# Swapping the second and third expert blocks, with reordered weight prefetch and smaller reserves in the shared tile pool

A Trainium2 kernel in Tile, reviewed for correctness before it was run.

## The reference

~~~python
import jax, jax.numpy as jnp
from jax import lax
import numpy as np
D_MODEL = 1024
BATCH = 1
SEQ = 512
DEPTH = 2
N_HEADS = 8
N_KV_HEADS = 2
HEAD_DIM = 64
ATTN_WIDTH = N_HEADS * HEAD_DIM
KV_WIDTH = N_KV_HEADS * HEAD_DIM
WINDOW = 128
BLOCK = 128
ROPE_DIM = HEAD_DIM // 4
ROPE_THETA = 500000.0
CONV_WIDTH = D_MODEL - ATTN_WIDTH
CONV_K = 3
MIX_WIDTH = ATTN_WIDTH + CONV_WIDTH
IN_WIDTH = ATTN_WIDTH + 2 * KV_WIDTH + 3 * CONV_WIDTH
SPLITS = (ATTN_WIDTH, ATTN_WIDTH + KV_WIDTH, ATTN_WIDTH + 2 * KV_WIDTH,
          ATTN_WIDTH + 2 * KV_WIDTH + CONV_WIDTH, ATTN_WIDTH + 2 * KV_WIDTH + 2 * CONV_WIDTH)
N_EXPERT_GROUPS = 4
EXPERTS_PER_GROUP = 8
N_EXPERTS = N_EXPERT_GROUPS * EXPERTS_PER_GROUP
TOP_K = 2
D_EXPERT = 512
MOE_BLOCK = 256
EPS = 1e-6
NEG_INF = -1e30
kernel_name = "hymba_style_hybrid_encoder"
def rmsnorm(x, g):
    xf = x.astype(jnp.float32)
    y = xf * lax.rsqrt(jnp.mean(xf * xf, axis=-1, keepdims=True) + EPS)
    return (y * g.astype(jnp.float32)).astype(x.dtype)
def rope_tables(seq):
    pos = jnp.arange(seq, dtype=jnp.float32)
    inv_freq = ROPE_THETA ** (-jnp.arange(0, ROPE_DIM, 2, dtype=jnp.float32) / ROPE_DIM)
    ang = pos[:, None] * inv_freq[None, :]
    return jnp.cos(ang)[:, None, :], jnp.sin(ang)[:, None, :]
def partial_rope(x, cos, sin):
    half = ROPE_DIM // 2
    xf = x.astype(jnp.float32)
    x1, x2, rest = xf[..., :half], xf[..., half:ROPE_DIM], xf[..., ROPE_DIM:]
    out = jnp.concatenate([x1 * cos - x2 * sin, x2 * cos + x1 * sin, rest], axis=-1)
    return out.astype(x.dtype)
def windowed_gqa_with_sink(q, k, v, sink):
    b, s = q.shape[0], q.shape[1]
    nb = s // BLOCK
    grp = N_HEADS // N_KV_HEADS
    qb = q.reshape(b, nb, BLOCK, N_KV_HEADS, grp, HEAD_DIM)
    def band(t):
        tp = jnp.pad(t, ((0, 0), (BLOCK, BLOCK), (0, 0), (0, 0)))
        tp = tp.reshape(b, nb + 2, BLOCK, N_KV_HEADS, HEAD_DIM)
        return jnp.concatenate([tp[:, :-2], tp[:, 1:-1], tp[:, 2:]], axis=2)
    kb, vb = band(k), band(v)
    scores = jnp.einsum('bnqhgd,bnkhd->bnhgqk', qb, kb,
                        preferred_element_type=jnp.float32) * (HEAD_DIM ** -0.5)
    qi = jnp.arange(BLOCK)[:, None]
    kj = jnp.arange(3 * BLOCK)[None, :]
    k_pos = (jnp.arange(nb)[:, None, None] - 1) * BLOCK + kj
    mask = (jnp.abs(kj - BLOCK - qi) <= WINDOW) & (k_pos >= 0) & (k_pos < s)
    scores = jnp.where(mask[None, :, None, None], scores, NEG_INF)
    sink_col = jnp.broadcast_to(
        sink.astype(jnp.float32).reshape(N_KV_HEADS, grp)[None, None, :, :, None, None],
        scores.shape[:-1] + (1,))
    probs = jax.nn.softmax(jnp.concatenate([scores, sink_col], axis=-1), axis=-1)[..., :-1]
    out = jnp.einsum('bnhgqk,bnkhd->bnqhgd', probs.astype(v.dtype), vb)
    return out.reshape(b, s, ATTN_WIDTH)
def centred_short_conv(u, w):
    up = jnp.pad(u, ((0, 0), (1, 1), (0, 0)))
    return up[:, :-2] * w[0] + up[:, 1:-1] * w[1] + up[:, 2:] * w[2]
def hybrid_mixer(h, w_in, sink, conv_w, g_attn, g_conv, w_out, cos, sin):
    b, s, _ = h.shape
    proj = h @ w_in
    q, k, v, gate_b, gate_c, u = jnp.split(proj, SPLITS, axis=-1)
    q = partial_rope(q.reshape(b, s, N_HEADS, HEAD_DIM), cos, sin)
    k = partial_rope(k.reshape(b, s, N_KV_HEADS, HEAD_DIM), cos, sin)
    v = v.reshape(b, s, N_KV_HEADS, HEAD_DIM)
    y_attn = windowed_gqa_with_sink(q, k, v, sink)
    y_conv = gate_b * centred_short_conv(gate_c * u, conv_w)
    y = jnp.concatenate([rmsnorm(y_attn, g_attn), rmsnorm(y_conv, g_conv)], axis=-1)
    return y @ w_out
def hierarchical_moe(h, w_rg, b_rg, w_re, b_re, w_gate, w_up, w_down):
    b, s, d = h.shape
    t = b * s
    xf = h.reshape(t, d)
    group_logits = (xf @ w_rg).astype(jnp.float32) + b_rg.astype(jnp.float32)
    group_prob = jax.nn.softmax(group_logits, axis=-1)
    grp = jnp.argmax(group_logits, axis=-1)
    p_grp = jnp.take_along_axis(group_prob, grp[:, None], axis=-1)
    expert_logits = ((xf @ w_re).astype(jnp.float32) + b_re.astype(jnp.float32)
                     ).reshape(t, N_EXPERT_GROUPS, EXPERTS_PER_GROUP)
    in_group = jnp.take_along_axis(expert_logits, grp[:, None, None], axis=1)[:, 0]
    top_logit, top_local = lax.top_k(in_group, TOP_K)
    gates = p_grp * jax.nn.softmax(top_logit, axis=-1)
    experts = grp[:, None] * EXPERTS_PER_GROUP + top_local
    a = t * TOP_K
    flat_e = experts.reshape(a)
    flat_tok = jnp.arange(a, dtype=jnp.int32) // TOP_K
    flat_g = gates.reshape(a)
    order = jnp.argsort(flat_e)
    e_sorted, tok_sorted, g_sorted = flat_e[order], flat_tok[order], flat_g[order]
    counts = jnp.bincount(flat_e, length=N_EXPERTS)
    starts = jnp.cumsum(counts) - counts
    padded = (counts + MOE_BLOCK - 1) // MOE_BLOCK * MOE_BLOCK
    padded_end = jnp.cumsum(padded)
    dest = (padded_end - padded)[e_sorted] + jnp.arange(a) - starts[e_sorted]
    n_blocks = -(-a // MOE_BLOCK) + N_EXPERTS
    cap = n_blocks * MOE_BLOCK
    slot_tok = jnp.zeros((cap,), jnp.int32).at[dest].set(tok_sorted)
    block_expert = jnp.minimum(
        jnp.searchsorted(padded_end, jnp.arange(n_blocks) * MOE_BLOCK, side='right'),
        N_EXPERTS - 1)
    x_slots = xf[slot_tok].reshape(n_blocks, MOE_BLOCK, d)
    def expert_block(args):
        xb, e = args
        return (jax.nn.silu(xb @ w_gate[e]) * (xb @ w_up[e])) @ w_down[e]
    y_slots = lax.map(expert_block, (x_slots, block_expert)).reshape(cap, d)
    y_assign = y_slots[dest] * g_sorted[:, None].astype(h.dtype)
    y = jax.ops.segment_sum(y_assign, tok_sorted, num_segments=t)
    return y.reshape(b, s, d)
def setup_inputs(seed: int = 0) -> dict:
    key = jax.random.key(seed)
    ks = jax.random.split(key, 17)
    f32 = jnp.float32
    nrm = lambda k, shape, scale: jax.random.normal(k, shape, f32) * scale
    res_scale = (2.0 * DEPTH) ** -0.5
    return {
        "x": nrm(ks[0], (BATCH, SEQ, D_MODEL), 1.0),
        "norm_mix": 1.0 + nrm(ks[1], (DEPTH, D_MODEL), 0.02),
        "w_in": nrm(ks[2], (DEPTH, D_MODEL, IN_WIDTH), D_MODEL ** -0.5),
        "attn_sink": nrm(ks[3], (DEPTH, N_HEADS), 0.5),
        "conv_w": nrm(ks[4], (DEPTH, CONV_K, CONV_WIDTH), CONV_K ** -0.5),
        "norm_attn_out": 1.0 + nrm(ks[5], (DEPTH, ATTN_WIDTH), 0.02),
        "norm_conv_out": 1.0 + nrm(ks[6], (DEPTH, CONV_WIDTH), 0.02),
        "w_out": nrm(ks[7], (DEPTH, MIX_WIDTH, D_MODEL), MIX_WIDTH ** -0.5 * res_scale),
        "norm_ffn": 1.0 + nrm(ks[8], (DEPTH, D_MODEL), 0.02),
        "w_router_group": nrm(ks[9], (DEPTH, D_MODEL, N_EXPERT_GROUPS), D_MODEL ** -0.5),
        "b_router_group": nrm(ks[10], (DEPTH, N_EXPERT_GROUPS), 0.01),
        "w_router_expert": nrm(ks[11], (DEPTH, D_MODEL, N_EXPERTS), D_MODEL ** -0.5),
        "b_router_expert": nrm(ks[12], (DEPTH, N_EXPERTS), 0.01),
        "w_expert_gate": nrm(ks[13], (DEPTH, N_EXPERTS, D_MODEL, D_EXPERT), D_MODEL ** -0.5),
        "w_expert_up": nrm(ks[14], (DEPTH, N_EXPERTS, D_MODEL, D_EXPERT), D_MODEL ** -0.5),
        "w_expert_down": nrm(ks[15], (DEPTH, N_EXPERTS, D_EXPERT, D_MODEL), D_EXPERT ** -0.5 * res_scale),
        "norm_final": 1.0 + nrm(ks[16], (D_MODEL,), 0.02),
    }
def reference(x, norm_mix, w_in, attn_sink, conv_w, norm_attn_out, norm_conv_out, w_out,
              norm_ffn, w_router_group, b_router_group, w_router_expert, b_router_expert,
              w_expert_gate, w_expert_up, w_expert_down, norm_final):
    cos, sin = rope_tables(x.shape[1])
    for l in range(DEPTH):
        x = x + hybrid_mixer(rmsnorm(x, norm_mix[l]), w_in[l], attn_sink[l], conv_w[l],
                             norm_attn_out[l], norm_conv_out[l], w_out[l], cos, sin)
        x = x + hierarchical_moe(rmsnorm(x, norm_ffn[l]), w_router_group[l], b_router_group[l],
                                 w_router_expert[l], b_router_expert[l], w_expert_gate[l],
                                 w_expert_up[l], w_expert_down[l])
    return rmsnorm(x, norm_final)
_drawn_inputs = setup_inputs
def setup_inputs(seed=0):
    import zlib
    import numpy as np
    out = dict(_drawn_inputs(seed))
    spreads = {}
    factors = {'attn_sink': 8.0,
     'norm_attn_out': 3.4,
     'norm_conv_out': 3.776,
     'norm_ffn': 2.805,
     'b_router_group': 5.68,
     'b_router_expert': 5.755,
     'norm_final': 2.864}
    for name, (base, spread) in spreads.items():
        noise = np.random.default_rng([zlib.crc32(name.encode()), seed]).standard_normal(out[name].shape)
        drawn = base * np.exp(spread * noise) if base else spread * noise
        out[name] = __import__('jax').numpy.asarray(drawn.astype(out[name].dtype))
    for name, factor in factors.items():
        out[name] = (out[name] * factor).astype(out[name].dtype)
    return out
~~~

## The kernel before

This version passed the check below.

Parts that the change does not touch are left out, as marked.

~~~python
from contextlib import ExitStack
import numpy as np
import concourse.bass as bass
import concourse.tile as tile
from concourse import mybir
from concourse._compat import with_exitstack
F32 = mybir.dt.float32
F32R = mybir.dt.float32r
BF16 = mybir.dt.bfloat16
I32 = mybir.dt.int32
AF = mybir.ActivationFunctionType
OP = mybir.AluOpType
AX = mybir.AxisListType
P = 128
D = 1024
S = 512
NT = S // P
ND = D // P
DEPTH = 2
H = 8
HD = 64
E = 32
G = 4
EG = 8
DE = 512
NEG = -1e30
EPS = 1e-6
ROPE = 16
HALF = 8
FAR = 65536.0
PAIRS = [r + HALF if r < HALF else r - HALF if r < ROPE else r for r in range(32)]
STATIC = 4
BLOCKS = [
    [(0, 64), (1, 64)],
    [(2, 64), (3, 64)],
    [(19, 32), (20, 32), (21, 32), (22, 32)],
    [(8, 64), (9, 64)],
    [(5, 96), (29, 32)],
    [(16, 64), (23, 32), (24, 32)],
    [(10, 64), (11, 64)],
    [(17, 64), (25, 32), (26, 32)],
    [(4, 128)],
    [(6, 96), (30, 32)],
    [(12, 64), (13, 64)],
    [(7, 96), (31, 32)],
    [(14, 64), (15, 64)],
    [(18, 64), (27, 32), (28, 32)],
]
NBLK = len(BLOCKS)
RANK, BASE, SLOTS, OFF, FIRST = [], [], [], [], []
for _b, _blk in enumerate(BLOCKS):
    FIRST.append(len(RANK))
    _o = 0
    for _r, _c in _blk:
        RANK.append(_r)
        BASE.append(_b * P + _o)
        SLOTS.append(_c)
        OFF.append(_o)
        _o += _c
    assert _o == P
assert sorted(RANK) == list(range(E)) and min(SLOTS) == 32 and RANK[:STATIC] == list(range(STATIC))
GROUPS = [(0, 1), (2,), (3, 4), (5, 6), (7, 8), (9, 10), (11, 12), (13,)]
GROUP_OF = {b: j for j, g in enumerate(GROUPS) for b in g}
WHOLE = 3
SUMS = {3: [0], 4: [1, 2], 5: [3, 4]}
MAXB = 32
NROW = 3 + 2 * E
def tiles_of(off, n):
    out = []
    while n:
        w = 128 if n >= 128 else 64 if n >= 64 else 32
        out.append((off, w))
        off, n = off + w, n - w
    return out
_cols = {}
_n = 0
for _name, _w in (("id", P), ("tri", P), ("iota", S), ("tok", NT), ("base", 1), ("slots", 1), ("order", 1), ("below", E + 1),
                  ("force", E), ("first", E), ("rev", G), ("rank", 4), ("sel", 2 + E)):
    _cols[_name] = (_n, _n + _w)
    _n += _w
C_N = _n
M_N = 2 * S + 3 * P
def shape_constants():
    c = np.zeros((P, C_N), np.float32)
    def put(name, v):
        a, b = _cols[name]
        c[:len(v), a:b] = v
    ones = np.ones((P, 1), np.float32)
    put("id", np.eye(P))
    put("tri", np.arange(P)[:, None] < np.arange(P)[None, :])
    put("iota", ones * np.arange(S)[None, :])
    put("tok", np.arange(P)[:, None] + P * np.arange(NT)[None, :] + 1)
    for name, v in (("base", BASE), ("slots", SLOTS), ("order", np.arange(E))):
        put(name, np.array(v)[:, None])
    put("below", np.arange(E)[:, None] < np.arange(E + 1)[None, :])
    force = (E - 1 - np.arange(E)).astype(np.float32)
    force[:STATIC] = 2.0 ** (21 - np.arange(STATIC))
    put("force", ones * force[None, :])
    sel = np.zeros((NROW, 2 + E), np.float32)
    sel[0, 0] = sel[1, 1] = sel[2, 1] = 1.0
    for n in range(2):
        sel[3 + n * E:3 + n * E + E, 2:] = np.eye(E)
    put("sel", sel)
    put("first", np.eye(E)[:1].T * np.ones((1, E)))
    put("rev", ones * (G - np.arange(G))[None, :])
    a, _ = _cols["rank"]
    c[:E, a] = RANK
    c[:E, a + 1] = force
    c[:E, a + 2] = SLOTS
    m = np.zeros((P, M_N), np.float32)
    pos = np.arange(S, dtype=np.float32)
    inv = np.float32(500000.0) ** (-np.arange(0, ROPE, 2, dtype=np.float32) / np.float32(ROPE))
    ang = pos[:, None] * inv[None, :].astype(np.float32)
    cos, sin = np.cos(ang).astype(np.float32), np.sin(ang).astype(np.float32)
    m[:, :S] = 1.0
    for b in (0, HD):
        for d in range(HALF):
            for r, sign in ((b + d, -1.0), (b + d + HALF, 1.0)):
                m[r, :S] = cos[:, d]
                m[r, S:2 * S] = sign * sin[:, d]
    qi, kj = np.arange(P)[:, None], np.arange(3 * P)[None, :]
    m[:, 2 * S:2 * S + 3 * P] = np.where(np.abs(kj - P - qi) <= P, 0.0, NEG)
    return np.concatenate([c, m], axis=1)
OSPLIT = [(kh, n, kk) for kh in (1, 0) for n in range(2) for kk in range(2)]
STEP = "P P K P S s T0 e T1 t1 n P R t0 w P P V v P P"
LATE = 1
PIN_MOE = NBLK
PINNED = "TG"
HEAD = "c0 c1 c2 n0 n1 t0 n2 w0 t1 t2 c3 a0 n3 w1 t3 a1 b0 b1"
HEAD1 = "c0 c1 c2 n0 x0 n1 t0 w0 x1 c3 n2 t1 w1 n3 a0 t2 a1 t3 b0 b1"
AHEAD = [2, 3]
BANKS = [["DF", "AA", "CC", "DF"], ["DF", "AA", "BB", "CC"]]
R_ATT, R_CNV, R_W, R_F, R_L = 0, 4, 8, 20, 28
N4 = 42
N2 = 6
KEEP_MIX, KEEP_OUT, KEEP_ROUTE, KEEP_FIRST, KEEP_SECOND, KEEP_PARTS, KEEP_LATE, KEEP_MOE = 28, 27, 5, 6, 8, 18, 20, 15
class Engine:
    def __init__(self, tc, engine):
        self.tc, self.engine, self.pinned = tc, engine, False
    def __getattr__(self, name):
        fn = getattr(self.engine, name)
        return (lambda *args, **kw: self.tc.keep_in_program_order(fn(*args, **kw))) if self.pinned else fn
@with_exitstack
def trunk(ctx, tc, x_d, norm_mix, w_in, attn_sink, conv_w, norm_attn_out, norm_conv_out, w_out,
          norm_ffn, w_rg, b_rg, w_re, b_re, w_gate, w_up, w_down, norm_final, consts, out, overflow=True):
    nc = tc.nc
    V, A, T, GP = (Engine(tc, e) for e in (nc.vector, nc.scalar, nc.tensor, nc.gpsimd))
    ctx.enter_context(tc.manual_schedule(engines={mybir.EngineType.SP}))
    fix = ctx.enter_context(tc.tile_pool(name="fix", bufs=1))
    t4p = ctx.enter_context(tc.tile_pool(name="t4", bufs=N4))
    t2p = ctx.enter_context(tc.tile_pool(name="t2", bufs=N2))
    smp = ctx.enter_context(tc.tile_pool(name="sm", bufs=1))
    psp = ctx.enter_context(tc.tile_pool(name="ps", bufs=2, space=bass.MemoryType.PSUM))
    def t4(shape, dt=F32):
        return t4p.tile(list(shape), dt, name="t4", tag="t4")
    def t2(shape, dt=F32):
        return t2p.tile(list(shape), dt, name="t2", tag="t2")
    def ps(tag, shape=(P, 512)):
        return psp.tile(list(shape), F32, name=tag, tag=tag, bufs=1 if tag in "DF" else 2)
    def small(name, shape, dt=F32, bufs=1):
        return smp.tile(list(shape), dt, name=name, tag=name, bufs=bufs)
    def f(ap):
        return ap.bitcast(F32)
    todo = []
    live = {}
    mem = {"held": 0, "keep": KEEP_MIX, "routed": -1, "experts": False}
    expert_of = {}
    def rows(w, n):
        return w.rearrange("(k p) c -> p k c", p=P)
    def load(key, shape, src, gate=-1):
        todo.append((key, shape, src, gate))
    FT = [("k", 4), ("v", 5), (("q", 0), 0)]
    for c in range(4):
        FT += [(("u", c), 14 + c), (("c", c), 10 + c), (("b", c), 6 + c)]
        if c < 3:
            FT.append((("q", c + 1), c + 1))
    for l in range(DEPTH):
        load(("gm", l), (P, D), norm_mix[l][None, :].broadcast_to([P, D]))
        for n, (_, c) in enumerate(FT):
            load(("in", l, n), (P, ND, P), rows(w_in[l][:, c * P:(c + 1) * P], ND))
            if n == 0:
                load(("rope", l), (P, 2, S), consts[:, C_N:C_N + 2 * S].rearrange("p (a b) -> p a b", a=2))
                load(("mask", l), (P, 3 * P), consts[:, C_N + 2 * S:C_N + M_N])
        for kh in (1, 0):
            for n in range(2):
                for kk in range(2):
                    k0 = kh * 512 + kk * 256
                    load(("out", l, kh, n, kk), (P, 2, 512), rows(w_out[l][k0:k0 + 256, n * 512:(n + 1) * 512], 2))
        for blk in range(NBLK):
            os = range(FIRST[blk], FIRST[blk] + len(BLOCKS[blk]))
            part = [(kq, nm, w, o) for kq in range(4) for nm, w in (("g", w_gate), ("u", w_up)) for o in os]
            if blk:
                part.sort(key=lambda p: p[3] >= STATIC)
            for kq, nm, w, o in part:
                load((nm, l, o, kq), (P, 2, DE), (w, l, o, kq * 256, kq * 256 + 256), l if o >= STATIC else -1)
            for kq in range(4):
                for o in os:
                    load(("d", l, o, kq), (P, D), (w_down, l, o, kq * P, kq * P + P), l if o >= STATIC else -1)
    load(("gz",), (P, D), norm_final[None, :].broadcast_to([P, D]))
    todo.reverse()
    def expert(l, o):
        if (l, o) not in expert_of:
            expert_of[l, o] = nc.values_load(
                perm[l][o:o + 1, 0:1], engines=[mybir.EngineType.SP], min_val=0, max_val=E - 1,
                skip_runtime_bounds_check_because="a permutation of the experts' numbers")
        return expert_of[l, o]
    perm = {}
    def room(key):
        return max(mem["keep"], KEEP_MIX) if key[0] in ("gm", "in", "rope", "mask", "out") and mem["experts"] else mem["keep"]
    def pump(most=10 ** 6):
        while most and todo and mem["held"] < N4 - room(todo[-1][0]) and todo[-1][3] <= mem["routed"]:
            key, shape, src, _ = todo.pop()
            if isinstance(src, tuple):
                w, l, o, k0, k1 = src
                if o < STATIC:
                    src = w[l, o][k0:k1]
                else:
                    src = w[l][bass.ds(expert(l, o), 1), k0:k1, :].rearrange("o p f -> (o p) f")
                if len(shape) == 3:
                    src = src.rearrange("(p i) c -> p i c", i=2)
            t = t4(shape)
            nc.sync.dma_start(t, src)
            live[key] = t
            mem["held"] += 1
            most -= 1
    def keep(n):
        mem["keep"] = n
        pump()
    def done(key):
        del live[key]
        mem["held"] -= 1
        pump()
    fix.tile([P, 64], F32, name="gap")
    x = fix.tile([P, NT, D], F32, name="x")
    cst = fix.tile([P, C_N], F32, name="cst")
    npar = DEPTH * R_L
    par = t2([npar, P])
    sink = fix.tile([P, DEPTH, H], F32, name="sink")
    rb = fix.tile([P, DEPTH, G + E], F32, name="rb")
    wr = fix.tile([P, DEPTH, ND, G + E], F32, name="wr")
    def load_x(t):
        nc.sync.dma_start(x[:, t], x_d[0, t * P:(t + 1) * P, :])
    load_x(0)
    pump(1)
    nc.sync.dma_start(cst[:, :P], consts[:, :P])
    for t in range(1, NT):
        load_x(t)
    pump(6)
    nc.sync.dma_start(cst[:, P:], consts[:, P:C_N])
    gf = fix.tile([P, DEPTH, ND], F32, name="gf")
    for l in range(DEPTH):
        nc.sync.dma_start(gf[:, l].rearrange("p (c i) -> p c i", i=2), norm_ffn[l].rearrange("(c p i) -> p c i", p=P, i=2))
        b = l * R_L
        for src, o, n in ((norm_attn_out, R_ATT, 4), (norm_conv_out, R_CNV, 4), (norm_ffn, R_F, ND)):
            nc.sync.dma_start(par[b + o:b + o + n, :], src[l].rearrange("(r p) -> r p", p=P))
        nc.sync.dma_start(par[b + R_W:b + R_W + 12, :], conv_w[l].rearrange("t (r p) -> (t r) p", p=P))
    nc.sync.dma_start(sink, attn_sink[None].broadcast_to([P, DEPTH, H]))
    pump(6)
    nc.sync.dma_start(rb[:, :, :G], b_rg[None].broadcast_to([P, DEPTH, G]))
    nc.sync.dma_start(rb[:, :, G:], b_re[None].broadcast_to([P, DEPTH, E]))
    for l in range(DEPTH):
        nc.sync.dma_start(wr[:, l, :, :G], w_rg[l].rearrange("(k p) e -> p k e", p=P))
        nc.sync.dma_start(wr[:, l, :, G:], w_re[l].rearrange("(k p) e -> p k e", p=P))
    pump()
    def C(name):
        a, b = _cols[name]
        return cst[:, a:b]
    ident, iota = C("id"), C("iota")
    onesf = fix.tile([P, 1], F32, name="onesf")
    V.memset(onesf, 1.0 / 512)
    mhalf = fix.tile([P, 4], F32, name="mhalf")
    V.memset(mhalf, -0.5)
    onesb = fix.tile([P, P], BF16, name="onesb")
    V.memset(onesb, 1.0)
    manyb = fix.tile([P, E], BF16, name="manyb")
    V.memset(manyb, float(E))
    trib = fix.tile([P, P], BF16, name="trib")
    prm = fix.tile([P, npar], F32, name="prm")
    tr = fix.tile([P, NT, 2], F32, name="tr")
    def pin(*engines):
        for e in (V, A, T, GP):
            e.pinned = e in engines
    def late_parameters():
        was = [e for e in (V, A, T, GP) if e.pinned]
        pin(V, T)
        V.tensor_copy(trib, C("tri"))
# ... lines 287 to 305 left out
    def row_rstd(t, o=None):
        ss = small("ss", [P, 1], bufs=4)
        junk = t2([P, D], BF16)
        A.activation(junk, x[:, t], AF.Square, scale=D ** -0.5, accum_out=ss)
        return rstd_of(ss, small("rstd", [P, 1], bufs=8) if o is None else o)
    def halves_rstd(p):
        ss = small("ssh", [P, 2], bufs=4)
# ... lines 313 to 317 left out
        return o
    def split(src, scale, hi, lo, engine=V):
        if scale is None:
            A.activation(hi, src, AF.Copy)
            engine.tensor_sub(lo, src, f(hi))
        else:
            A.activation(hi, src, AF.Copy, scale=scale)
            V.scalar_tensor_tensor(lo, src, scale, f(hi), op0=OP.mult, op1=OP.subtract)
    def chunk(t, k):
        c = k // 2
        return x[:, t, c * 256:(c + 1) * 256].rearrange("p (q i) -> p i q", i=2)[:, k % 2]
    wsp = {}
    def wsplit(l, n):
        hi, lo = t4([P, ND, P], F32R), t4([P, ND, P], F32R)
        split(live["in", l, n], None, hi, lo, GP if n < 2 else V)
        wsp[n] = (hi, lo)
        done(("in", l, n))
    def mixer(l, before):
# ... lines 336 to 340 left out
        rs, hs, xq = {}, {}, {}
        def proj(n, p, k0, k1, s=slice(0, S)):
            hi, lo = wsp[n]
            for k in range(k0, k1):
                a, b = hhi[k // 2][:, k % 2, s], hlo[k // 2][:, k % 2, s]
                T.matmul(p[:, s], hi[:, k], a, start=k == 0, stop=False)
# ... lines 347 to 349 left out
        def stage(what, t):
            if what == "c":
                xq[t] = before(t)
                rs[t] = halves_rstd(xq[t]) if xq[t] else row_rstd(t)
            elif what == "x":
                for n in range(2):
                    if xq[t]:
                        A.activation(x[:, t, n * 512:(n + 1) * 512], xq[t][n], AF.Copy)
            elif what == "n" and xq[t]:
                hs[t] = t4([P, D])
                for n in range(2):
# ... lines 361 to 367 left out
            elif what in "ab":
# ... lines 369 to 371 left out
                proj(t, pp[t], 0, ND, slice(s * 256, s * 256 + 256))
            else:
                h = hs.pop(t)
                for kh in range(2):
# ... lines 376 to 391 left out
        SM, PT, Y = {}, {}, {}
# ... lines 393 to 426 left out
        def take(what, p):
            if what == "k":
                roped(p, 1.0, take_k)
            elif what == "v":
                a = t2([P, S])
                A.activation(a, p, AF.Copy)
                pend.append(lambda: take_v(a))
            elif what[0] == "q":
                roped(p, HD ** -0.5, lambda a: take_q(what[1], a))
            elif what[0] == "u":
                st["u"] = t2([P, S])
                A.activation(st["u"], p, AF.Copy)
            elif what[0] == "c":
# ... lines 440 to 446 left out
                V.scalar_tensor_tensor(v, cu[:, 2:S + 2], cw[:, 2, c:c + 1], v, op0=OP.mult, op1=OP.add)
            else:
                c = what[1]
                V.tensor_mul(yc[c // 2][:, c % 2], p, st["u"])
# ... lines 451 to 453 left out
        def sums(kind, c, y):
            n = 0 if kind == "c" else 1
            if c == 0:
                A.activation(sqs[:, n], y, AF.Square)
# ... lines 458 to 463 left out
            def rest():
                for t in range(NT):
                    T.matmul(ssp[:, n, t:t + 1], sqs[:, n, t * P:(t + 1) * P], onesf, start=n == 0 and t == 0,
                             stop=True, skip_group_check=True)
            pend.append(rest)
# ... lines 469 to 473 left out
        def span(i):
            return max(i - 1, 0), min(i + 1, NT - 1)
        def scores(u):
            j, i = u
            k0, k1 = span(i)
            w = (k1 - k0 + 1) * P
            nb = small("nb", [P, 4, 2], bufs=3)
            sm = t4([P, 2, 3 * P])
            sp = []
            for hf in range(2):
                s = ps("C")
                g, qs, ks = j // 2, slice(i * P, (i + 1) * P), slice(k0 * P, (k1 + 1) * P)
                T.matmul(s[:, :w], q[j][:, hf, qs], k2[:, g, ks], start=True, stop=False)
                T.matmul(s[:, :w], q[j][:, hf, qs], kl[:, g, ks], start=False, stop=True)
                sp.append(s)
            SM[u] = (sm, nb, sp)
        def greatest(u):
            j, i = u
            k0, k1 = span(i)
            w, m0 = (k1 - k0 + 1) * P, (k0 - i + 1) * P
            sm, nb, sp = SM[u]
            for hf in range(2):
# ... lines 496 to 500 left out
        def exps(u):
            k0, k1 = span(u[1])
            w = (k1 - k0 + 1) * P
            sm, nb, _ = SM[u]
            for hf in range(2):
# ... lines 506 to 508 left out
        def normalise(u):
            k0, k1 = span(u[1])
            w = (k1 - k0 + 1) * P
            sm, nb, _ = SM[u]
            V.tensor_add(nb[:, 2], nb[:, 2], nb[:, 3])
# ... lines 514 to 516 left out
        def turn(u, hf):
            k0, k1 = span(u[1])
            n = k1 - k0 + 1
            if hf == 0:
                PT[u] = t4([P, 2, 3 * P], F32R), t4([P, 2, 3 * P], F32R), {}
            w = PT[u][2][hf] = ps("B")
            transpose4(w, [SM[u][0][:, hf, b * P:(b + 1) * P] for b in range(n)])
        def turned(u, hf):
            k0, k1 = span(u[1])
            n = k1 - k0 + 1
            split(PT[u][2][hf][:, :n * P], None, *(m[:, hf, :n * P] for m in PT[u][:2]))
            if hf:
                del SM[u]
        def values(u):
            j, i = u
            k0, k1 = span(i)
            hi, lo, _ = PT.pop(u)
            y, g = ps("D", (P, 2, P)), j // 2
            Y[u] = y
            for b in range(k1 - k0 + 1):
                c = slice(b * P, (b + 1) * P)
                T.matmul(y, v2[:, k0 + b, g].rearrange("p a c -> p (a c)"), hi[:, :, c], start=b == 0, stop=False,
                         skip_group_check=True)
                T.matmul(y[:HD], v2[:, k0 + b, g, 0], lo[:, :, c], start=False, stop=b == k1 - k0, skip_group_check=True)
        def valued(u):
            j, i = u
# ... lines 543 to 554 left out
        def step(n, parts, ahead, before):
            a, b = units.get(n), units.get(n - 1)
            for what in STEP.split():
# ... lines 558 to 564 left out
                elif m == "w":
                    ahead()
                elif m in "Ssen" and a:
                    {"S": scores, "s": greatest, "e": exps, "n": normalise}[m](a)
                elif m in "Tt" and b:
                    {"T": turn, "t": turned}[m](b, int(what[1]))
                elif m in "Vv" and b:
                    {"V": values, "v": valued}[m](b)
        wo, rr_of, yhi, ylo = {}, {}, {}, {}
# ... lines 574 to 579 left out
        def osplit(kh, n, kk):
# ... lines 581 to 583 left out
            done(("out", l, kh, n, kk))
        nf = len(FT)
        PINS = [dict(T=T, V=V, A=A, G=GP)[c] for c in PINNED]
        pin(*PINS)
        def last():
            pass
        for n in range(nf):
            p = pp[n] if n in pp else ps("A")
            def ahead():
                if n + 2 < nf:
                    pin(*(PINS if n >= 2 else [V, A, T]))
                    wsplit(l, n + 2)
                    pin(*PINS)
                else:
                    osplit(*OSPLIT[n + 2 - nf])
                if l == 0 and n == 2:
                    late_parameters()
                if l == 0 and n == 10:
                    router_weights()
            def part(k):
                if n not in pp:
                    proj(n, p, k, k + 1)
                if n == nf - 1 and k > 4:
                    ysplit(1, k - 5)
            step(n, [lambda k=k: part(k) for k in range(ND)], ahead, last)
            def last(n=n, p=p):
                take(FT[n][0], p)
                del wsp[n]
        done(("rope", l))
        keep(KEEP_OUT)
        last()
        ysplit(1, 3)
        def out_part(kh, n, t, rr):
            p = ps("A")
            s = slice(t * P, (t + 1) * P)
            def part(k0, k1):
                for k in range(k0, k1):
                    hi, lo = wo[kh, n, k // 2]
                    yh, yl = (m[kh, k // 2][:, k % 2, s] for m in (yhi, ylo))
                    T.matmul(p, yh, hi[:, k % 2], start=k == 0, stop=False)
                    T.matmul(p, yh, lo[:, k % 2], start=False, stop=False)
                    T.matmul(p, yl, hi[:, k % 2], start=False, stop=k == 3)
                if k1 == 4:
                    xs = x[:, t, n * 512:(n + 1) * 512]
                    V.scalar_tensor_tensor(xs, p, rr()[:, t:t + 1], xs, op0=OP.mult, op1=OP.add)
            return part
        def out_group(*a):
            out_part(*a)(0, 4)
        groups = [(1, n, t) for n in range(2) for t in range(NT)]
        for n in range(nf, nf + 4):
            parts = []
            for _ in range(2):
                part = out_part(*groups.pop(0), lambda: half_rstd(0))
                parts += [lambda k=k, part=part: part(k, k + 1) for k in range(4)]
            step(n, parts, lambda: osplit(*OSPLIT[n + 2 - nf]), lambda: ysplit(0, n - nf) if n < nf + 3 else None)
        done(("mask", l))
        pin()
# ... lines 641 to 647 left out
        for t in range(e):
            out_group(0, 0, t, ra)
            if t:
# ... lines 651 to 655 left out
                rt.ranks(t - 1)
                for kh in range(2 if t - 1 < e - 2 else 0):
                    rt.gather(t - 1, kh)
            out_group(0, 1, t, ra)
            rt.mean(t)
        pin(T, A, GP)
        part = out_part(0, 0, e, ra)
        part(0, 2)
        for kh in range(2):
            rt.turn(e - 1, kh)
            rt.taken(e - 1, kh)
        part(2, 4)
        pin(T, A, GP, V)
        for kh in range(2):
            rt.logits(e - 1, kh)
        part = out_part(0, 1, e, ra)
        part(0, 2)
        rt.turn(e, 0)
        rt.taken(e, 0)
        rt.choose(e - 1)
        rt.mean(e, 0)
        part(2, 4)
        rt.gather(e - 2, 0)
        rt.mean(e, 1)
        rt.turn(e, 1)
        rt.taken(e, 1, V)
        keep(KEEP_ROUTE)
        rt.logits(e, 0)
        rt.ranks(e - 1)
# ... lines 685 to 694 left out
    def router(l):
        L = small("L", [P, NT, G + E])
# ... lines 697 to 702 left out
        rev, io32 = C("rev"), iota[:, :E]
        n0 = len(BLOCKS[0])
        far = small("far", [P, NT, n0])
        oh = t4([P, NT, P])
# ... lines 707 to 709 left out
        class rt:
# ... lines 711 to 724 left out
            def taken(t, kh, engine=A):
                xt[t, kh] = t2([P, 4, P])
                p = xp.pop((t, kh)).rearrange("p (k t) -> p k t", k=4)
                if engine is A:
                    A.activation(xt[t, kh], p, AF.Copy)
                else:
                    V.tensor_copy(xt[t, kh], p)
            def logits(t, kh):
# ... lines 733 to 735 left out
                for k in range(4):
                    T.matmul(lg[0][:, t], w[:, k], wr[:, l, kh * 4 + k], start=t == 0 and kh == 0 and k == 0,
                             stop=kh == 1 and k == 3, skip_group_check=True)
            def choose(t):
                V.scalar_tensor_tensor(L[:, t], lg[0][:, t], tr[:, t, 1:2], rb[:, l], op0=OP.mult, op1=OP.add)
# ... lines 741 to 752 left out
            def ranks(t):
# ... lines 754 to 757 left out
                for e in range(n0):
                    V.tensor_scalar(oh[:, t, OFF[e]:OFF[e] + SLOTS[e]], iota[:, :SLOTS[e]], rk[:, t, e:e + 1],
                                    far[:, t, e:e + 1], op0=OP.subtract, op1=OP.is_equal)
                V.tensor_scalar(oh2[:, t], io32, i8[:, t, 1:2], None, op0=OP.is_equal)
            def gather(t, kh):
                if t == 0:
                    pg[kh] = ps("FC"[kh], (P, 4, P))
                for k in range(4):
                    T.matmul(pg[kh][:, k], chunk(t, kh * 4 + k), oh[:, t], start=t == 0 and k == 0,
                             stop=t == NT - 1, skip_group_check=True)
            st = dict(ranks=ranks, gather=gather, pg=pg, L=L, v=v, oh1=oh1, oh2=oh2, wk=wk, me=me, ge=ge, rks=rks, gt=gt, ab=ab, m8=m8, oh=oh, rk=rk)
        return rt
    def counts(q):
# ... lines 771 to 775 left out
        for t in range(NT):
            T.matmul(kc[:E, 0:1], ab[:, t], manyb[:, 0:1], start=False, stop=t == NT - 1)
        T.matmul(kr[:E], C("first")[:E], C("force")[:E], start=True, stop=False)
        for t in range(NT):
            T.matmul(kr[:E], manyb, ab[:, t], start=False, stop=t == NT - 1)
        q.update(kc=kc, kr=kr)
    def order(l, q):
# ... lines 783 to 797 left out
        perm[l] = pm
        mem["routed"] = l
        q.update(sc=sc, mt=mt)
    def route(l, q):
# ... lines 802 to 817 left out
    def gates(q):
# ... lines 819 to 835 left out
        for n, oh in ((0, q["oh1"]), (1, q["oh2"])):
            V.tensor_tensor(wk, oh, ob, op=OP.mult)
            V.tensor_reduce(col(18 + n), wk, axis=AX.X, op=OP.add)
            V.tensor_tensor(wk, io32, v[:, 18 + n, :, None].to_broadcast([P, NT, E]), op=OP.is_equal)
            V.tensor_tensor(gt if n == 0 else wk, wk, v[:, 10 + n, :, None].to_broadcast([P, NT, E]), op=OP.mult)
        V.tensor_add(gt, gt, wk)
        return gt
# ... lines 843 to 858 left out
    def places(q, nbb):
# ... lines 860 to 880 left out
        V.tensor_reduce(et, eb, axis=AX.X, op=OP.add)
        V.tensor_scalar(et, et, float(E - 1), None, op0=OP.min)
        ni = small("ni", [1, 4], I32)
        V.tensor_copy(ni[:, 0:1], bs[0:1, E:E + 1])
        return et, ni
    def spill(l, q, et, nblk):
# ... lines 887 to 892 left out
        with tc.If(nblk > 0), tc.For_i(0, nblk, 1):
# ... lines 894 to 917 left out
            for n in range(2):
                p = ps("B")
                for t in range(NT):
                    for i in range(2):
                        T.matmul(p, oh[:, t], xs[t][i][:, n * 4:(n + 1) * 4].rearrange("p c q -> p (c q)"),
                                 start=t == 0 and i == 0, stop=t == NT - 1 and i == 1)
                V.tensor_copy(hr[:, n * 512:(n + 1) * 512], p)
            so = small("so", [P, 2])
# ... lines 926 to 934 left out
            for c in range(ND // 2):
                for n, (src, p) in enumerate(((w_gate, pg), (w_up, pu))):
                    w = wbuf[2 * (c % 2) + n].rearrange("p (i f) -> p i f", i=2)
                    nc.sync.dma_start(w, src[l][bass.ds(ev, 1), c * 256:(c + 1) * 256, :].rearrange(
                        "o (p i) f -> (o p) i f", i=2))
                    for i in range(2):
# ... lines 941 to 950 left out
            for c in range(4):
                w = wbuf[c]
                nc.sync.dma_start(w, w_down[l][bass.ds(ev, 1), c * P:(c + 1) * P, :].rearrange("o p f -> (o p) f"))
                for n in range(2):
                    T.matmul(py[n], at[:, c], w[:, n * 512:(n + 1) * 512], start=c == 0, stop=c == 3)
# ... lines 956 to 969 left out
    def moe(l, before):
# ... lines 971 to 973 left out
        def onehot(j):
            b, w = GROUPS[j][0], len(GROUPS[j]) * P
            sq = small("sq", [P, 2, NT], bufs=2)
            GP.tensor_scalar(sq, q["v"][:, 16:18, :], -float(b * P), None, op0=OP.add)
# ... lines 978 to 1001 left out
        def gather(j, c):
            b, w = GROUPS[j][0], len(GROUPS[j]) * P
            if c % 4 == 0:
                hg.setdefault(b, []).append(t4([P, 4, 2 * P]))
            p = ps("B", (P, 2, 2 * P))
            for cc in range(2):
                for t in range(NT):
                    for i in range(2):
                        T.matmul(p[:, cc, :w], q["xs"][t][i][:, c + cc], ohq[j][:, t, :w], start=t == 0 and i == 0,
                                 stop=t == NT - 1 and i == 1)
            for cc in range(2):
                A.activation(hg[b][c // 4][:, c % 4 + cc, :w], p[:, cc, :w], AF.Copy, scale=g_ffn[:, c + cc:c + cc + 1])
# ... lines 1014 to 1024 left out
        def rows_of(j):
            w = len(GROUPS[j]) * P
            p = ps("B", (P, 2 * P))
            for t in range(NT):
# ... lines 1029 to 1031 left out
        def slots(j):
            m = len(GROUPS[j])
            p = ps("B", (P, 2, 2 + E))
            for n in range(m):
# ... lines 1036 to 1038 left out
            for n, b in enumerate(GROUPS[j]):
                tg[b] = g[:, n]
                for o in range(FIRST[b], FIRST[b] + len(BLOCKS[b])):
                    for s, w in tiles_of(OFF[o], SLOTS[o]):
                        V.tensor_copy(g[s:s + w, n, 2:3], p[s:s + w, n, 2 + o:3 + o])
        def block(b, between):
            os = range(FIRST[b], FIRST[b] + len(BLOCKS[b]))
            w = min(SLOTS[o] & -SLOTS[o] for o in os)
            pieces = [(o, s, w) for o in os for s in range(OFF[o], OFF[o] + SLOTS[o], w)]
            pg, pu = ps("A"), ps("A")
            for kq in range(4):
                for nm, p in (("g", pg), ("u", pu)):
                    for k in range(2):
                        for o, s, w in pieces:
                            T.matmul(p[s:s + w], hidden(b, kq * 2 + k)[:, s:s + w], live[nm, l, o, kq][:, k],
                                     start=kq == 0 and k == 0, stop=kq == 3 and k == 1)
                    for o in os:
                        done((nm, l, o, kq))
                between.get(kq, lambda: None)()
            if b < WHOLE:
                del hg[b]
            elif b == GROUPS[GROUP_OF[b]][-1]:
                del hg[GROUPS[GROUP_OF[b]][0]]
            a = t2([P, DE])
            rs = tg[b][:, 1:2]
            A.activation(a, pg, AF.Silu, scale=rs)
            V.scalar_tensor_tensor(a, pu, rs, a, op0=OP.mult, op1=OP.mult)
            between.get("a", lambda: None)()
            p = ps("B")
            transpose4(p, [a[:, c * P:(c + 1) * P] for c in range(4)])
            at = t2([P, 4, P])
            A.activation(at, p.rearrange("p (c t) -> p c t", c=4), AF.Copy)
            between.get("t", lambda: None)()
            between.get("y", lambda: None)()
            py = [ps("C"), ps("C")]
            for c in range(4):
# ... lines 1075 to 1114 left out
        pin(T)
        keep(KEEP_FIRST)
        def rest():
            route(l, q)
            onehot(0)
            st["gt"] = gates(q)
            table()
        def first():
            gather1(1, 0, 2)
            rows_of(0)
            gather1(1, 2, 4)
            slots(0)
        def both(*what):
            return lambda: [fn() for fn in what]
        def all_parts():
            mem["keep"] = KEEP_PARTS
            for t in range(NT):
                parts(t)
        for b in range(NBLK):
# ... lines 1134 to 1141 left out
            late = SUMS.get(b, [b - 1])
            c = [lambda t=t: [combine(n, t) for n in late] for t in range(NT)]
            j = GROUP_OF[b] + 1
            if b == 0:
                mem["experts"] = True
                btw = {0: lambda: order(l, q), 1: rest, 3: first, "a": lambda: gather1(1, 4, ND)}
            elif b == 1:
                mem["keep"] = KEEP_SECOND
                btw = {1: lambda: onehot(1), "a": both(lambda: rows_of(1), lambda: gather1(2, 0, 4)),
                       "t": both(lambda: slots(1), lambda: gather1(2, 4, ND))}
            elif b == 2:
                ga = [lambda k=k: gather(j, k) for k in range(0, ND, 2)]
                btw = {0: lambda: onehot(j), 2: all_parts, "a": both(lambda: rows_of(j), ga[0], ga[1]),
                       "t": both(ga[2], lambda: slots(j), ga[3])}
            elif b == NBLK - 1:
                mem["keep"] = KEEP_MOE
                btw = {0: both(c[0], c[1]), 1: both(c[2], c[3]), "a": lambda: spill(l, q, *over),
                       "t": lambda: [begin(t) for t in range(AHEAD[l])]}
                if not overflow:
                    del btw["a"]
            elif b % 2:
                mem["keep"] = KEEP_LATE if b == 3 else KEEP_MOE
                ga = [lambda k=k: gather(j, k) for k in (0, 2)]
                btw = {1: lambda: onehot(j), "a": both(c[0], ga[0], c[1]), "t": both(c[2], ga[1], c[3])}
            else:
                ga = [lambda k=k: gather(j, k) for k in (4, 6)]
                btw = {"a": both(lambda: rows_of(j), c[0], ga[0], c[1]), "t": both(c[2], lambda: slots(j), ga[1], c[3])}
            pin(*((T,) if b < PIN_MOE else ()))
            if b == NBLK - 2:
                mem["keep"] = KEEP_MOE + 6
            block(b, btw)
        pin()
        mem["keep"] = KEEP_MIX if l < DEPTH - 1 else KEEP_MOE
        mem["experts"] = False
        return lambda t: finish(t) if l == DEPTH - 1 or t < AHEAD[l] else combine(NBLK - 1, t, BANKS[l][t])
    def nothing(t):
        pass
# ... lines 1179 to 1194 left out
_INS = ["x", "norm_mix", "w_in", "attn_sink", "conv_w", "norm_attn_out", "norm_conv_out", "w_out", "norm_ffn",
        "w_router_group", "b_router_group", "w_router_expert", "b_router_expert", "w_expert_gate", "w_expert_up",
        "w_expert_down", "norm_final"]
_OUTS = [((1, S, D), "float32")]
def build(shapes, **kw):
# ... lines 1200 to 1202 left out
    for name in _INS + ["consts"]:
        args.append(nc.dram_tensor(f"in_{name}_dram", shapes[f"in_{name}_dram"], F32, kind="ExternalInput").ap())
    for i, (shape, dtype) in enumerate(_OUTS):
        args.append(nc.dram_tensor(f"out_{i}_dram", shape, mybir.dt.from_np(np.dtype(dtype)), kind="ExternalOutput").ap())
# ... lines 1207 to 1217 left out
~~~

## The change

The change runs the block of four small routed experts (ranks 19 to 22) second and the block of fixed experts 2 and 3 third. Fourteen of the fixed block's weight loads need no routing result, so they move ahead of the routed block's loads and fill the DMA queue while the router still works. Whether an expert is fixed is now decided by `RANK[o] < STATIC` instead of by its position. The reserves `KEEP_ROUTE` and `KEEP_FIRST` shrink to 4 so that block 0's 24 weight tiles and the 14 early ones fit in the 42-slot pool together; `KEEP_SECOND` shrinks from 8 to 7.

~~~diff
--- before.py
+++ after.py
@@ -31,10 +31,10 @@
 PAIRS = [r + HALF if r < HALF else r - HALF if r < ROPE else r for r in range(32)]
 STATIC = 4
 BLOCKS = [
     [(0, 64), (1, 64)],
+    [(19, 32), (20, 32), (21, 32), (22, 32)],
     [(2, 64), (3, 64)],
-    [(19, 32), (20, 32), (21, 32), (22, 32)],
     [(8, 64), (9, 64)],
     [(5, 96), (29, 32)],
     [(16, 64), (23, 32), (24, 32)],
     [(10, 64), (11, 64)],
@@ -57,9 +57,9 @@
         SLOTS.append(_c)
         OFF.append(_o)
         _o += _c
     assert _o == P
-assert sorted(RANK) == list(range(E)) and min(SLOTS) == 32 and RANK[:STATIC] == list(range(STATIC))
+assert sorted(RANK) == list(range(E)) and min(SLOTS) == 32
 GROUPS = [(0, 1), (2,), (3, 4), (5, 6), (7, 8), (9, 10), (11, 12), (13,)]
 GROUP_OF = {b: j for j, g in enumerate(GROUPS) for b in g}
 WHOLE = 3
 SUMS = {3: [0], 4: [1, 2], 5: [3, 4]}
@@ -131,10 +131,11 @@
 AHEAD = [2, 3]
 BANKS = [["DF", "AA", "CC", "DF"], ["DF", "AA", "BB", "CC"]]
 R_ATT, R_CNV, R_W, R_F, R_L = 0, 4, 8, 20, 28
 N4 = 42
+AHEAD_OF = 14
 N2 = 6
-KEEP_MIX, KEEP_OUT, KEEP_ROUTE, KEEP_FIRST, KEEP_SECOND, KEEP_PARTS, KEEP_LATE, KEEP_MOE = 28, 27, 5, 6, 8, 18, 20, 15
+KEEP_MIX, KEEP_OUT, KEEP_ROUTE, KEEP_FIRST, KEEP_SECOND, KEEP_PARTS, KEEP_LATE, KEEP_MOE = 28, 27, 4, 4, 7, 18, 20, 15
 class Engine:
     def __init__(self, tc, engine):
         self.tc, self.engine, self.pinned = tc, engine, False
     def __getattr__(self, name):
@@ -188,15 +189,18 @@
                     load(("out", l, kh, n, kk), (P, 2, 512), rows(w_out[l][k0:k0 + 256, n * 512:(n + 1) * 512], 2))
         for blk in range(NBLK):
             os = range(FIRST[blk], FIRST[blk] + len(BLOCKS[blk]))
             part = [(kq, nm, w, o) for kq in range(4) for nm, w in (("g", w_gate), ("u", w_up)) for o in os]
-            if blk:
-                part.sort(key=lambda p: p[3] >= STATIC)
+            first = len(todo)
             for kq, nm, w, o in part:
-                load((nm, l, o, kq), (P, 2, DE), (w, l, o, kq * 256, kq * 256 + 256), l if o >= STATIC else -1)
+                load((nm, l, o, kq), (P, 2, DE), (w, l, o, kq * 256, kq * 256 + 256), l if RANK[o] >= STATIC else -1)
             for kq in range(4):
                 for o in os:
-                    load(("d", l, o, kq), (P, D), (w_down, l, o, kq * P, kq * P + P), l if o >= STATIC else -1)
+                    load(("d", l, o, kq), (P, D), (w_down, l, o, kq * P, kq * P + P), l if RANK[o] >= STATIC else -1)
+            if blk == 1:
+                routed = first
+            if blk == 2:
+                todo[routed:] = todo[first:first + AHEAD_OF] + todo[routed:first] + todo[first + AHEAD_OF:]
     load(("gz",), (P, D), norm_final[None, :].broadcast_to([P, D]))
     todo.reverse()
     def expert(l, o):
         if (l, o) not in expert_of:
@@ -211,10 +215,10 @@
         while most and todo and mem["held"] < N4 - room(todo[-1][0]) and todo[-1][3] <= mem["routed"]:
             key, shape, src, _ = todo.pop()
             if isinstance(src, tuple):
                 w, l, o, k0, k1 = src
-                if o < STATIC:
-                    src = w[l, o][k0:k1]
+                if RANK[o] < STATIC:
+                    src = w[l, RANK[o]][k0:k1]
                 else:
                     src = w[l][bass.ds(expert(l, o), 1), k0:k1, :].rearrange("o p f -> (o p) f")
                 if len(shape) == 3:
                     src = src.rearrange("(p i) c -> p i c", i=2)
~~~

## The check

The check is the build for the chip, then a run in the instruction-level simulator with its race detector on. The run must end, and the outputs must be finite and agree with the reference within bounds. The ways it can end:

A. it passes
B. a data race: two accesses to the same memory (SBUF, PSUM or DRAM) that nothing orders, a PSUM bank conflict among them
C. a semaphore race: a wait that different increments can meet, or an increment or clear that is not ordered with a wait and can change what the wait sees
D. deadlock or hang: instructions wait on each other for ever, whether the build finds the cycle, the simulator stops, or the run times out
E. NaN or inf turns up in an output or on the way
F. wrong values: finite, but they differ from the reference by more than the check allows
G. a read of memory that was never written or still holds another tile's data, or an access out of bounds
H. the build refuses the kernel: no space, an operand or instruction that the hardware rules do not allow, or a check of the builder such as low-precision accumulation
I. the chip stops the program with an error

## The review, before the run

**Indices.** Positions are now block 0: o=0,1; block 1: o=2..5 (ranks 19–22); block 2: o=6,7 (ranks 2,3). `force` pins ranks 0–3 to experts 0–3, so `w[l, RANK[o]]` reads the right expert. `BASE`, `SLOTS`, `OFF` and the `rank` columns are rebuilt from `BLOCKS`. The early gather (`for e in range(n0)`) touches only block 0, which is unchanged. Safe as far as shown.

**Removed sort.** Before, no block after block 0 mixed fixed and routed positions, so the sort did nothing. Safe.

**Shapes.** `pieces` at 0/32/64/96 and `tiles_of` handled this four-expert block before, as block 2. Safe.

**Gate and SP order.** Block 0 (24) and 14 loads of block 2 have gate -1. Block 1's loads wait for `mem["routed"] = l`, set in `order` after kq=0. Everything `order` needs lies earlier on SP. Safe.

**Missing keys in `live`.**
- Block 0: 38 held, then 24 releases bring 24 loads of block 1, leaving 14+24.
- Block 1 (cap 42-7=35): kq0 brings 5 loads, and each later kq brings 8. All of kq3 and the d tiles arrive before use.
- The rest of block 2 and 11 tiles of block 3 arrive by the end of block 1.

No KeyError.

**Slots in blocks 0 and 1.** With 38 held there are 4 slots for the one-hot, the next hidden tile and block 0's output. That is tight but plausible. Block 1 at 35 held looks fine.

**Slots in block 2: least trust.** `KEEP_SECOND` stays in force until `all_parts` runs after kq=2.
- Before: cap 34, and block 2 had four experts. kq=3 releases 8 tiles after `all_parts`, leaving 26 held and 16 slots for others.
- Now: cap 35, and block 2 has two experts. kq=3 releases only 4, leaving 31 held (8 d tiles and 23 of block 3) and 11 slots for others. `KEEP_PARTS` stops new loads but frees nothing.

T is pinned. Before the d matmuls it must run `rows_of(2)`, four `gather(2, …)` calls, the transposes and `slots(2)`. The t4 tiles those need are:
- `xs[t][i]`, all 4×2, since each gather loops over every t and i. The table's hi/lo rows beside a single token row reaching 512 point to F32R one-hots rather than bf16, so the parts are probably 4 KiB each: 8 slots.
- `ohq[2]`, [P, 4, 256]: 1.
- `hg[3]`, two tiles. The evacuations of `gather(2,0)` and `gather(2,2)` write the first, those of `gather(2,4)` and `gather(2,6)` the second: 2.
- The outputs of blocks 0 and 1. `SUMS` combines them only in blocks 3 and 4, and the rest of SBUF has little room for 4 KiB tiles: at least 2.

That makes 13 against 11. The old order had 26+13=39 of 42; the new one needs 44.

The remaining releases are all behind T. The d tiles need `py`, block 3's weights need block 3, and blocks 0 and 1 need their combines. T itself waits, at the latest, for B buffers whose evacuation into `hg[3]` has no slot. First writes follow code order, so these tiles cannot overtake the block 3 loads. That is a cycle. `KEEP_MOE = 15` agrees with 8 parts, 4 hidden tiles, a one-hot and 2 outputs.

**What could clear it.** `parts` and the output tiles lie in omitted lines. If the parts were bf16 packed into four tiles, the need would be 9 and everything would fit.

**Races, numerics.** Semaphores come from the framework. Arithmetic per expert is unchanged, and PSUM tags and banks are untouched.

Chances: A 0.32, B 0.01, C 0.01, D 0.58, E 0.01, F 0.03, G 0.01, H 0.03, I 0.00.

Forecast: D

## The result

The version deadlocked.

~~~text
DeadlockException: Deadlock detected!
Tile jc_11428 (needed by I-11429, InstMemset from kernel.py::895) is waiting for a slot of tag 'jc' (without tag= or offset=, a tile's tag is its name) of pool 'sm' (bufs=1); all of that tag's slots are held by jc_5637.
Tile sq_4197 (needed by I-4198, InstTensorScalarPtr from kernel.py::981) is waiting for a slot of tag 'sq' (without tag= or offset=, a tile's tag is its name) of pool 'sm' (bufs=2); all of that tag's slots are held by sq_3102, sq_3654.
Tile t4_2918 (needed by I-2920, InstTensorTensor from kernel.py::1004) is waiting for a slot of tag 't4' (without tag= or offset=, a tile's tag is its name) of pool 't4' (bufs=42); all of that tag's slots are held by t4_1901, t4_2557, t4_2558, t4_2694, t4_2696, t4_2698, t4_2778, t4_2780, t4_2782, t4_2784, t4_2794, t4_2799, t4_2804, t4_2806, t4_2816, t4_2818, t4_2820, t4_2822, t4_2832, t4_2834, t4_2836, t4_2838, t4_2840, t4_2841, t4_2854, t4_2856, t4_2862, t4_2864, t4_2868, t4_2881, t4_2883, t4_2889, t4_2891, t4_2897, t4_2899, t4_2905, t4_2907, t4_2909, t4_2910, t4_2913, t4_2914, t4_2917.
If the tiles on a line above must be live at the same time, raise bufs= for their tag or give some of them another tag.
  line 1218, in kernel: nc = build({k: a.shape for k, a in arrays.items()})
  line 1211, in build: with tile.TileContext(nc, schedule_with_timeline_sim=True) as tc:
~~~

## The repair

A later version passed the same check. Against the failing version:

~~~diff
--- before.py
+++ after.py
@@ -26,20 +26,20 @@
 NEG = -1e30
 EPS = 1e-6
 ROPE = 16
 HALF = 8
 FAR = 65536.0
 PAIRS = [r + HALF if r < HALF else r - HALF if r < ROPE else r for r in range(32)]
 STATIC = 4
 BLOCKS = [
     [(0, 64), (1, 64)],
+    [(2, 64), (3, 64)],
     [(19, 32), (20, 32), (21, 32), (22, 32)],
-    [(2, 64), (3, 64)],
     [(8, 64), (9, 64)],
     [(5, 96), (29, 32)],
     [(16, 64), (23, 32), (24, 32)],
     [(10, 64), (11, 64)],
     [(17, 64), (25, 32), (26, 32)],
     [(4, 128)],
     [(6, 96), (30, 32)],
     [(12, 64), (13, 64)],
     [(7, 96), (31, 32)],
@@ -52,19 +52,19 @@
     FIRST.append(len(RANK))
     _o = 0
     for _r, _c in _blk:
         RANK.append(_r)
         BASE.append(_b * P + _o)
         SLOTS.append(_c)
         OFF.append(_o)
         _o += _c
     assert _o == P
-assert sorted(RANK) == list(range(E)) and min(SLOTS) == 32
+assert sorted(RANK) == list(range(E)) and min(SLOTS) == 32 and RANK[:STATIC] == list(range(STATIC))
 GROUPS = [(0, 1), (2,), (3, 4), (5, 6), (7, 8), (9, 10), (11, 12), (13,)]
 GROUP_OF = {b: j for j, g in enumerate(GROUPS) for b in g}
 WHOLE = 3
 SUMS = {3: [0], 4: [1, 2], 5: [3, 4]}
 MAXB = 32
 NROW = 3 + 2 * E
 def tiles_of(off, n):
     out = []
     while n:
@@ -126,19 +126,18 @@
 LATE = 1
 PIN_MOE = NBLK
 PINNED = "TG"
 HEAD = "c0 c1 c2 n0 n1 t0 n2 w0 t1 t2 c3 a0 n3 w1 t3 a1 b0 b1"
 HEAD1 = "c0 c1 c2 n0 x0 n1 t0 w0 x1 c3 n2 t1 w1 n3 a0 t2 a1 t3 b0 b1"
 AHEAD = [2, 3]
 BANKS = [["DF", "AA", "CC", "DF"], ["DF", "AA", "BB", "CC"]]
 R_ATT, R_CNV, R_W, R_F, R_L = 0, 4, 8, 20, 28
 N4 = 42
-AHEAD_OF = 14
 N2 = 6
 KEEP_MIX, KEEP_OUT, KEEP_ROUTE, KEEP_FIRST, KEEP_SECOND, KEEP_PARTS, KEEP_LATE, KEEP_MOE = 28, 27, 4, 4, 7, 18, 20, 15
 class Engine:
     def __init__(self, tc, engine):
         self.tc, self.engine, self.pinned = tc, engine, False
     def __getattr__(self, name):
         fn = getattr(self.engine, name)
         return (lambda *args, **kw: self.tc.keep_in_program_order(fn(*args, **kw))) if self.pinned else fn
 @with_exitstack
@@ -184,46 +183,43 @@
                 load(("mask", l), (P, 3 * P), consts[:, C_N + 2 * S:C_N + M_N])
         for kh in (1, 0):
             for n in range(2):
                 for kk in range(2):
                     k0 = kh * 512 + kk * 256
                     load(("out", l, kh, n, kk), (P, 2, 512), rows(w_out[l][k0:k0 + 256, n * 512:(n + 1) * 512], 2))
         for blk in range(NBLK):
             os = range(FIRST[blk], FIRST[blk] + len(BLOCKS[blk]))
             part = [(kq, nm, w, o) for kq in range(4) for nm, w in (("g", w_gate), ("u", w_up)) for o in os]
-            first = len(todo)
+            if blk:
+                part.sort(key=lambda p: p[3] >= STATIC)
             for kq, nm, w, o in part:
-                load((nm, l, o, kq), (P, 2, DE), (w, l, o, kq * 256, kq * 256 + 256), l if RANK[o] >= STATIC else -1)
+                load((nm, l, o, kq), (P, 2, DE), (w, l, o, kq * 256, kq * 256 + 256), l if o >= STATIC else -1)
             for kq in range(4):
                 for o in os:
-                    load(("d", l, o, kq), (P, D), (w_down, l, o, kq * P, kq * P + P), l if RANK[o] >= STATIC else -1)
-            if blk == 1:
-                routed = first
-            if blk == 2:
-                todo[routed:] = todo[first:first + AHEAD_OF] + todo[routed:first] + todo[first + AHEAD_OF:]
+                    load(("d", l, o, kq), (P, D), (w_down, l, o, kq * P, kq * P + P), l if o >= STATIC else -1)
     load(("gz",), (P, D), norm_final[None, :].broadcast_to([P, D]))
     todo.reverse()
     def expert(l, o):
         if (l, o) not in expert_of:
             expert_of[l, o] = nc.values_load(
                 perm[l][o:o + 1, 0:1], engines=[mybir.EngineType.SP], min_val=0, max_val=E - 1,
                 skip_runtime_bounds_check_because="a permutation of the experts' numbers")
         return expert_of[l, o]
     perm = {}
     def room(key):
         return max(mem["keep"], KEEP_MIX) if key[0] in ("gm", "in", "rope", "mask", "out") and mem["experts"] else mem["keep"]
     def pump(most=10 ** 6):
         while most and todo and mem["held"] < N4 - room(todo[-1][0]) and todo[-1][3] <= mem["routed"]:
             key, shape, src, _ = todo.pop()
             if isinstance(src, tuple):
                 w, l, o, k0, k1 = src
-                if RANK[o] < STATIC:
-                    src = w[l, RANK[o]][k0:k1]
+                if o < STATIC:
+                    src = w[l, o][k0:k1]
                 else:
                     src = w[l][bass.ds(expert(l, o), 1), k0:k1, :].rearrange("o p f -> (o p) f")
                 if len(shape) == 3:
                     src = src.rearrange("(p i) c -> p i c", i=2)
             t = t4(shape)
             nc.sync.dma_start(t, src)
             live[key] = t
             mem["held"] += 1
             most -= 1
~~~

## Which parts matter

Each of these was run through the same check:

- only the part of the repair at lines 35 to 36 (from `[(19, 32), (20, 32), (21, 32), (22, 32)],`) of the failing version: passed the check
- only the part of the repair at lines 61 to 61 (from `assert sorted(RANK) == list(range(E)) and min(SLOTS) == 32`) of the failing version: was refused by the build ("AssertionError:  /   line 61, in <module>: assert sorted(RANK) == list(range(E)) and min(SLOTS) == 32 and RANK[:STATIC] == list(range(STATIC))")

## Why

**The fault.** `BLOCKS` was reordered while `block` and the per-block schedule stayed tied to position. Block 2 is where `all_parts` runs, after kq=2. In the old order block 2 has four experts, so its kq=3 step frees eight weight tiles (g and u for each). In the new order it has two experts and frees four. `KEEP_SECOND` governs loading until `all_parts` sets `KEEP_PARTS`, and setting that only stops new loads.

**Counting the held tiles.** With `KEEP_SECOND = 7` the pump holds 42-7 = 35 weights when `all_parts` starts: 4 for kq=3 and 8 down tiles of block 2, and 23 of block 3. The 42 holders in the message fit this with kq=3 already run:
- Eight loads, t4_2694 to t4_2794, are the down tiles.
- The jumps 2794 to 2799 and 2799 to 2804 fit the `values_load` calls for block 3's two experts.
- From t4_2799, 11 block 3 loads reach t4_2838. Twelve more run from t4_2854 to t4_2907 without t4_2868. That makes 23.
- After t4_2907 come t4_2909/2910, t4_2913/2914 and t4_2917/2918: two tiles and two instruction numbers per call. These fit `parts(0)`, `parts(1)` and `parts(2)`. The waiter is the second tile of `parts(2)`.
- Six are left. t4_2868 fits `onehot(2)`. The adjacent pairs 2557/2558 and 2840/2841 fit the outputs of blocks 0 and 1. t4_1901 is not identifiable.

So 31 + 5 + 6 = 42, and three more part tiles are still wanted, then two for `hg[3]`.

**The cycle.** Every t4 holder precedes t4_2918 in code. For the holders identified above, the instructions that would free them come after it. T is pinned, and `gather(2, 0)` reads `q["xs"][t][i]` for every t and i. It stands after `all_parts` and before the matmuls that read block 2's down tiles. Block 3's weights and the combines of blocks 0 and 1 come later still. T therefore waits for the part tile, and the part tile waits for a slot whose release, for every holder identified above, stands behind T's waiting matmuls. The `sq` and `jc` waiters have higher numbers than t4_2918. They look like consequences, since their holders come after it too.

**The repair.** Swapping the two `BLOCKS` lines back was enough by itself: that part alone passed. It cures the shortage, because kq=3 of block 2 again frees eight, leaving 27 weights. With 8 parts, 2 hidden tiles, 1 one-hot and 4 output tiles that makes 42, or 43 if t4_1901 is still held. In that case the second hidden tile, which `gather(2, 4)` fills, would have to wait for a release, such as that of the one-hot after `gather(2, 6)`. The lines shown do not settle which holds.

The same run kept `AHEAD_OF`, the `todo[routed:]` splice and the `RANK[o] < STATIC` tests, so removing them is not part of the cure. The restored sort does nothing here, since no block after block 0 mixes fixed and routed positions. The assertion cures nothing: restored alone, it refuses the kernel. It merely forbids the new order. The reduced `KEEP` values remain in the version that passed, so they are not a fault with the old order.

**Keeping the new order.** Undoing only `KEEP_SECOND` to 8 would leave 30 weights. With 8 parts, 1 one-hot and 4 output tiles that is 43 by the same inferred count, still too many (not run). A value of 11 would restore 27 after kq=3 (not run).

**Not settled.** Source line 1004 is among lines left out. That it lies in `parts`, and what the adjacent pairs and t4_1901 hold, is inferred from numbering and position.

## On a chip

The build stops with the exception, so no program reaches a chip; the shortage is of the 42 SBUF slots that the kernel gives the `t4` pool. If the same circular waits were issued by hand, the kernel would hang, since the Trainium skill's "Debugging Trainium Hangs" lists an unsatisfiable set of dependencies or semaphore waits as a cause of kernel hangs.

## The review in hindsight

The review was right in letter and place. The deciding step was its count for block 2: "kq=3 releases only 4, leaving 31 held (8 d tiles and 23 of block 3) and 11 slots for others." The holder list agrees with that number. It also saw that `KEEP_PARTS` "stops new loads but frees nothing", and that T, pinned, has to pass the gathers before the down matmuls.

Two details are looser than the evidence. "The outputs of blocks 0 and 1" were put at "at least 2"; the pairs 2557/2558 and 2840/2841 suggest two tiles each. With the rest as the review counted it, that makes the need 15 for 11 slots where the review had 13, or 16 with t4_1901. The review also placed T's wait "at the latest, for B buffers whose evacuation into `hg[3]` has no slot". The message stops sooner, at a sixth part tile, before any tile of `hg[3]`. Both rest on lines left out, and neither changes the conclusion.

## What to carry to other kernels

When work items of different sizes are reordered in a schedule that assigns actions by position, recount the shared pool at each position: how many slots the prefetch holds, how many the next step frees, and how many new tiles must be written before the next release. A limit that stops further loads returns no slot already taken. Here the reorder alone turned eight releases into four at the point where eight new tiles were wanted, and undoing only the reorder passed with the smaller reserves still in place.
